# A change to a kernel

A Trainium2 kernel in raw Bass. Each change is traced through the code before it is run; then its result is given, and at the end why.

## The inputs

From the reference program:

~~~python
D_MODEL = 1024
BATCH = 1
SEQ = 256
DEPTH = 1
DEC_BATCH = 1
DEC_SEQ = 2048
PAST_LEN = 128
ATT_HEADS = 8
KV_HEADS = 2
HEAD_DIM = 64
GQA_GROUP = ATT_HEADS // KV_HEADS
ATT_W = ATT_HEADS * HEAD_DIM
WINDOW = 128
BLOCK = 128
N_BUCKETS = 32
MAX_DIST = 128
HY_CH = D_MODEL - ATT_W
SHORT_K = 3
FILTER_HIDDEN = 64
N_BANDS = 16
POS_DIM = 1 + 2 * N_BANDS
FAST_DECAY_PCT = 0.3
SLOW_DECAY_PCT = 1.5
DECAY_TARGET = 1e-2
IN_W = 3 * HY_CH + (ATT_HEADS + 2 * KV_HEADS) * HEAD_DIM
D_FF = -(-8 * D_MODEL // (3 * 256)) * 256
EPS = 1e-6
kernel_name = "hymba_style_hyena_window_gqa_encoder"
_drawn_inputs = setup_inputs
def setup_inputs(seed: int = 0) -> dict:
    key = jax.random.key(seed)
    ks = jax.random.split(key, 24)
    nrm = lambda k, shape, s: jax.random.normal(k, shape, jnp.float32) * s
    return {
        "x_prompt": nrm(ks[0], (BATCH, SEQ, D_MODEL), 1.0),
        "x_sample": nrm(ks[1], (DEC_BATCH, DEC_SEQ, D_MODEL), 1.0),
        "norm1": 1.0 + nrm(ks[2], (DEPTH, D_MODEL), 0.02),
        "w_in": nrm(ks[3], (DEPTH, D_MODEL, IN_W), D_MODEL ** -0.5),
        "conv_w": nrm(ks[4], (DEPTH, SHORT_K, 3 * HY_CH), SHORT_K ** -0.5),
        "conv_b": nrm(ks[5], (DEPTH, 3 * HY_CH), 0.02),
        "f_w1": nrm(ks[6], (DEPTH, POS_DIM, FILTER_HIDDEN), POS_DIM ** -0.5),
        "f_b1": nrm(ks[7], (DEPTH, FILTER_HIDDEN), 0.02),
        "f_freq": 1.0 + nrm(ks[8], (DEPTH, FILTER_HIDDEN), 0.02),
        "f_w2": nrm(ks[9], (DEPTH, FILTER_HIDDEN, FILTER_HIDDEN), FILTER_HIDDEN ** -0.5),
        "f_b2": nrm(ks[10], (DEPTH, FILTER_HIDDEN), 0.02),
        "f_w3": nrm(ks[11], (DEPTH, FILTER_HIDDEN, 2 * HY_CH), FILTER_HIDDEN ** -0.5),
        "hy_skip": nrm(ks[12], (DEPTH, HY_CH), 1.0),
        "q_gain": 1.0 + nrm(ks[13], (DEPTH, HEAD_DIM), 0.02),
        "k_gain": 1.0 + nrm(ks[14], (DEPTH, HEAD_DIM), 0.02),
        "sink": nrm(ks[15], (DEPTH, ATT_HEADS), 0.5),
        "rel_bias": nrm(ks[16], (N_BUCKETS, ATT_HEADS), 0.5),
        "hy_gain": 1.0 + nrm(ks[17], (DEPTH, HY_CH), 0.02),
        "at_gain": 1.0 + nrm(ks[18], (DEPTH, ATT_W), 0.02),
        "w_out": nrm(ks[19], (DEPTH, D_MODEL, D_MODEL), D_MODEL ** -0.5),
        "norm2": 1.0 + nrm(ks[20], (DEPTH, D_MODEL), 0.02),
        "w_gate_up": nrm(ks[21], (DEPTH, D_MODEL, 2 * D_FF), D_MODEL ** -0.5),
        "w_down": nrm(ks[22], (DEPTH, D_FF, D_MODEL), D_FF ** -0.5),
    }
def setup_inputs(seed=0):
    import zlib
    import numpy as np
    out = dict(_drawn_inputs(seed))
    spreads = {}
    factors = {'conv_b': 3.008,
     'f_b1': 3.137,
     'f_freq': 5.406,
     'f_b2': 2.736,
     'q_gain': 5.386,
     'k_gain': 5.625,
     'sink': 8.0,
     'hy_gain': 5.013,
     'at_gain': 5.449,
     'norm2': 5.226}
    for name, (base, spread) in spreads.items():
        noise = np.random.default_rng([zlib.crc32(name.encode()), seed]).standard_normal(out[name].shape)
        drawn = base * np.exp(spread * noise) if base else spread * noise
        out[name] = __import__('jax').numpy.asarray(drawn.astype(out[name].dtype))
    for name, factor in factors.items():
        out[name] = (out[name] * factor).astype(out[name].dtype)
    return out
~~~

## The kernel

This version passes the check below. Parts that the changes do not touch are left out, as marked.

~~~python
import math
from contextlib import ExitStack
import concourse.bass as bass
from concourse import mybir
P = 128
D = 1024
KT = D // P
LS, LP = 2048, 256
T = LS + LP
NTT = T // P
CH = 384
NCH = T // CH
HY = 512
CT = HY // P
HEADS, KVH, HD = 8, 2, 64
FF = 2816
# ... lines 17 to 27 left out
SB0 = 16512
# ... lines 29 to 61 left out
def triple(pe, out, still, moving, start, stop):
    pe.matmul(out, still[0], moving[0], start=start, stop=False)
    pe.matmul(out, still[0], moving[1], start=False, stop=False)
    return pe.matmul(out, still[1], moving[0], start=False, stop=stop)
# ... lines 66 to 89 left out
def front(nc, ctx, early, x, w_in, norm1, conv, gains, block_ones, ident_in, z, f_w1, f_w2, f_w3, f_cols, skip, decay, fwd, inv, p_fwd, p_inv, dft16,
          rel_bias, onehot, flip, row_dram, u_rows, y_rows, x0_dram, qk_dram, k2_dram, v2_dram, f_dram, kp_dram, k_dram, a_dram, z_dram):
    NG, ROUNDS = 3, 6
    GT = NTT // NG
    WD = GT * P + 4
# ... lines 95 to 140 left out
    def oc_free(engine, m):
        if m >= 2:
            g, at = (m - 2) // 10, (m - 2) % 10
# ... lines 144 to 218 left out
    xhi = pr.sb("xhi", [P, KT, WD], F32R)
    xlo = pr.sb("xlo", [P, KT, WD], F32R)
    raw = pr.sb("raw", [P, 2, KT, P])
    whi = pr.sb("whi", [P, 2, KT, P], F32R)
    wlo = pr.sb("wlo", [P, 2, KT, P], F32R)
# ... lines 224 to 267 left out
    uhi = ur.sb("uhi", [P, 2, HY], F32R)
    ulo = ur.sb("ulo", [P, 2, HY], F32R)
# ... lines 270 to 318 left out
    raw_in, w_high, w_low = r.sems("raw_in", 2), r.sem("w_high"), r.sem("w_low")
# ... lines 320 to 419 left out
    def sync(sp):
        def bring_x(n):
            if n >= 5:
                sp.wait_ge(x_turned, 2 * last_turn(n - 5) + 2)
            t = n % NTT
            sp.dma_start(xs[:, n % 5, :], x[t * P:(t + 1) * P, :]).then_inc(x_in[n % 5], 16)
        def bring_w(n):
            if n >= 2:
                sp.wait_ge(w_low, n - 1)
            pieces = columns(n)
            if len(pieces) == 1:
                col = pieces[0][0]
                for k in (0, 4):
                    sp.dma_start(raw[:, n % 2, k:k + 4, :], w_in[:, k:k + 4, col:col + P]).then_inc(raw_in[n % 2], 16)
            for col, size, to in pieces if len(pieces) > 1 else ():
                sp.dma_start(raw[:, n % 2, :, to:to + size], w_in[:, :, col:col + size]).then_inc(raw_in[n % 2], 16)
# ... lines 436 to 584 left out
    def gpsimd(pool):
# ... lines 586 to 590 left out
        def wave(half, layer):
            if half == 0:
                if layer == 0:
                    pool.wait_ge(f_consts, 16 * 7)
                    pool.tensor_tensor(w3[0:64, 0, :], w3in[0:64, 0, :], w3in[0:64, 1, :], ALU.add).then_inc(w3_sum, 1)
                    pool.tensor_tensor(w3[0:64, 1, :], w3in[0:64, 0, :], w3in[0:64, 1, :], ALU.subtract).then_inc(w3_sum, 1)
# ... lines 597 to 604 left out
            pool.tensor_scalar(w, a, 0.15915494309189535, ROUNDER, ALU.mult, ALU.add).then_inc(wrapped[1], 1)
            pool.wait_ge(wrapped[1], n + 1)
            pool.tensor_scalar(w, w, -ROUNDER, None, ALU.add).then_inc(wrapped[1], 1)
        def wave_mid(half, layer):
# ... lines 609 to 611 left out
            part = feat[0:64, NTT // 2:NTT, :].rearrange("p a b -> p (a b)")
            pool.wait_ge(wrapped[1], n + 2)
            pool.tensor_scalar(part, w, -TWO_PI_HI, None, ALU.mult).then_inc(wrapped[1], 1)
            pool.wait_ge(wrapped[1], n + 3)
            pool.tensor_tensor(a, part, a, ALU.add).then_inc(wrapped[1], 1)
            pool.wait_ge(wrapped[1], n + 4)
            pool.tensor_scalar(part, w, -TWO_PI_LO, None, ALU.mult).then_inc(wrapped[1], 1)
            pool.wait_ge(wrapped[1], n + 5)
            pool.tensor_tensor(a, part, a, ALU.add).then_inc(wrapped[1], 1)
# ... lines 621 to 676 left out
        def product_step(j):
# ... lines 678 to 683 left out
            pool.tensor_tensor(yf[:, 0, :], pa[:, 0, :], pb[:, 1, :], ALU.subtract).then_inc(y_summed, 1)
            pool.tensor_tensor(yf[:, 1, :], pa[:, 1, :], pb[:, 0, :], ALU.add).then_inc(y_summed, 1)
# ... lines 686 to 724 left out
    def tensor(pe):
# ... lines 726 to 780 left out
        def first_half(rd, i, c):
# ... lines 782 to 786 left out
            if c == 0:
                pe.wait_ge(w_low, first_unit(rd) + i + 1)
# ... lines 789 to 858 left out
        def u_step(t):
# ... lines 860 to 864 left out
            for c in range(2):
# ... lines 866 to 868 left out
                triple(pe, gen[:, 2 * (t % 2) + c, :], (ut[:, t % 2, 0, o], ut[:, t % 2, 1, o]), (uhi[:, t % 2], ulo[:, t % 2]), True, True).then_inc(u_spectral, 1)
# ... lines 870 to 936 left out
    def scalar(act):
# ... lines 938 to 946 left out
        def weights(n):
# ... lines 948 to 950 left out
            act.copy(whi[:, n % 2], raw[:, n % 2]).then_inc(w_high, 1)
        def turn(rd, j):
            q = turn_number(rd, j)
            if rd and j < 2:
                act.wait_ge(unit_done, 2 * first_unit(rd) - 1)
                if j == 0 and rd != NG:
                    act.copy(xhi[:, :, 0:1], xhi[:, :, GT * P:GT * P + 1].bitcast(F32)).then_inc(edge_high, 1)
            elif rd:
                act.wait_ge(unit_done, 2 * first_unit(rd))
            for h in range(2):
                act.wait_ge(x_turned, 2 * q + h + 1)
                got = turned[:, h, :].rearrange("p (k c) -> p k c", k=4)
                if j == GT:
                    act.copy(xhi[:, 4 * h:4 * h + 4, GT * P + 1:GT * P + 2], got[:, :, 0:1]).then_inc(x_high, 1)
                else:
                    act.copy(xhi[:, 4 * h:4 * h + 4, place(rd, j):place(rd, j) + P], got).then_inc(x_high, 1)
        def u_turn(e):
            was = v_event(e - 3)
            if was is not None:
# ... lines 970 to 972 left out
                act.copy(kvst[:, 0, :], turned[:, c, 0:CH]).then_inc(v_high, 1)
# ... lines 974 to 979 left out
            act.copy(ust[:, m % 2], turned[:, m % 2, 0:CH].rearrange("p (j c) -> p j c", j=3)).then_inc(u_copied, 1)
# ... lines 981 to 985 left out
        def evict(rd, i, c):
# ... lines 987 to 1028 left out
            if i == 7:
# ... lines 1030 to 1036 left out
                act.copy(kvst[:, 0, :], oc[:, c, :]).then_inc(k_high, 1)
        def wave(half, layer):
            if half == 0 and layer == 0:
                act.wait_ge(w3_sum, 4)
                act.copy(w3hi[:], w3[:]).then_inc(w3_high, 1)
        def wave_end(half, layer):
# ... lines 1043 to 1053 left out
            act.copy(feat[64:128, t, 0:1], feat[0:64, t, 0:1]).then_inc(feat_first, 1)
# ... lines 1055 to 1057 left out
        def feature_high(t):
            if t >= 2:
                act.wait_ge(made, t - 1)
            act.copy(fhi[:, t % 2, :], feat[:, t, :]).then_inc(f_high, 1)
        def part_out(w):
# ... lines 1063 to 1065 left out
            act.copy(out[:, w % 2, 0, :], gen[:, 2, :]).then_inc(copied_a, 1)
        def made_step(t):
            if t:
# ... lines 1069 to 1071 left out
                act.copy(hhi[:, (t - 1) % 2], h[:]).then_inc(h_high, 1)
# ... lines 1073 to 1081 left out
        def eighth_high(n):
# ... lines 1083 to 1086 left out
            act.copy(sahi[:, n // 2 % 2, o], sa[:, n // 2 % 2, o]).then_inc(a_high, 1)
# ... lines 1088 to 1090 left out
        def eighth(t, c):
# ... lines 1092 to 1098 left out
            act.copy(sout[:, t % 2, 0, :], gen[:, 2 * (t % 2), :]).then_inc(out_a, 1)
        def u_part(t):
# ... lines 1101 to 1103 left out
            act.copy(uhi[:, t % 2], us[:, t % 2]).then_inc(u_high, 1)
        def first_u():
            u_part(0)
        def u_step(t):
# ... lines 1108 to 1113 left out
            act.copy(uo[:, t % 2, 0, :], gen[:, 2 * (t % 2), :]).then_inc(uo_re, 1)
        def octet_high(t):
# ... lines 1116 to 1118 left out
            act.copy(ahi[:, t % 2], ha[:, t % 2]).then_inc(ha_high, 1)
        def y_part(j):
# ... lines 1121 to 1126 left out
            act.copy(yhi[:, j % 2], yf[:]).then_inc(y_high, 1)
# ... lines 1128 to 1132 left out
        def return_step(j):
            if j == NJ - 2:
                y_part(NJ - 1)
            if j >= 1:
                o = j - 1
                for c in range(2):
# ... lines 1139 to 1141 left out
                    act.copy(zo[:, o % 2, c, :], gen[:, 2 + c, :]).then_inc(z_copied, 1)
        def z_part(t):
# ... lines 1144 to 1146 left out
            act.copy(zhi[:, t % 2], iz[:, t % 2]).then_inc(z_high, 1)
        def first_z():
            z_part(0)
        def z_step(t):
# ... lines 1151 to 1155 left out
            act.copy(rows[:, t % 2, :], gen[:, t % 2, :]).then_inc(rows_copied, 1)
# ... lines 1157 to 1163 left out
    def vector(dve):
# ... lines 1165 to 1171 left out
        def weights(n):
            dve.wait_ge(w_high, n + 1)
            dve.tensor_tensor(wlo[:, n % 2], raw[:, n % 2], whi[:, n % 2].bitcast(F32), ALU.subtract).then_inc(w_low, 1)
        def turn(rd, j):
            q = turn_number(rd, j)
            if rd and j == 0:
                dve.wait_ge(unit_done, 2 * first_unit(rd) - 1)
                if rd == NG:
                    dve.memset(xhi[:, :, 0:1].bitcast(F32), 0.0).then_inc(edge_low, 1)
                    dve.memset(xlo[:, :, 0:1].bitcast(F32), 0.0).then_inc(edge_low, 1)
                else:
                    dve.tensor_copy(xlo[:, :, 0:1], xlo[:, :, GT * P:GT * P + 1].bitcast(F32)).then_inc(edge_low, 1)
            if not peeks(rd) and j == 2:
                dve.wait_ge(unit_done, 2 * first_unit(rd))
                dve.memset(xhi[:, :, 4 * P + 1:4 * P + 2].bitcast(F32), 0.0).then_inc(edge_low, 1)
                dve.memset(xlo[:, :, 4 * P + 1:4 * P + 2].bitcast(F32), 0.0).then_inc(edge_low, 1)
            for h in range(2):
# ... lines 1189 to 1194 left out
                dve.tensor_tensor(xlo[:, 4 * h:4 * h + 4, o], got, xhi[:, 4 * h:4 * h + 4, o].bitcast(F32), ALU.subtract).then_inc(x_low, 1)
# ... lines 1196 to 1204 left out
        def evict(rd, i, c):
            if is_hyena(rd, i):
                j = hyena_number(rd, i, c)
                n = CH + 2 if split_chunk(rd, c) else CH
                typ, k, at = (i % 2, i // 2, i % 2) if rd < NG else (2, x0_tile(i), x0_tile(i) % 2)
                w, to = cw[:, typ, k, :], cx[:, at, c, 0:n]
                dve.wait_ge(centred, j + 1)
                dve.scalar_tensor_tensor(to, acc[:, c, 0:n], w[:, 0:1], to, ALU.mult, ALU.add).then_inc(tapped, 1)
                dve.wait_ge(tapped, j + 1)
                dve.scalar_tensor_tensor(to, acc[:, c, 2:2 + n], w[:, 2:3], to, ALU.mult, ALU.add).then_inc(hyena_out, 1)
            elif 10 * (rd - NG) < query_number(rd, i, c) <= 10 * (rd - NG + 1):
                finish(query_number(rd, i, c) - 1)
            if rd >= NG and i == 7:
                dve.wait_ge(k_high, 2 * (rd - NG) + c + 1)
                dve.tensor_tensor(kvst[:, 1, :], oc[:, c, :], kvst[:, 0, :].bitcast(F32), ALU.subtract).then_inc(k_low, 1)
        def u_turn(e):
            was = v_event(e - 3)
            if was is not None:
                g, c = was[0] - NG, was[1]
                dve.wait_ge(v_high, 2 * g + c + 1)
                dve.tensor_tensor(kvst[:, 1, :], turned[:, c, 0:CH], kvst[:, 0, :].bitcast(F32), ALU.subtract).then_inc(v_low, 1)
        def wave(half, layer):
# ... lines 1227 to 1234 left out
            dve.tensor_scalar(thirds(a), mlp, cols[:, 2 * layer:2 * layer + 1], cols[:, 1:2], ALU.add, ALU.mult).then_inc(phased, 1)
# ... lines 1236 to 1238 left out
            dve.tensor_scalar(w, a, 0.15915494309189535, ROUNDER, ALU.mult, ALU.add).then_inc(wrapped[0], 1)
            dve.wait_ge(wrapped[0], 4 * layer + 1)
            dve.tensor_scalar(w, w, -ROUNDER, None, ALU.add).then_inc(wrapped[0], 1)
        def wave_mid(half, layer):
# ... lines 1243 to 1245 left out
            if layer:
                dve.wait_ge(w3_high, 1)
                dve.tensor_tensor(w3lo[:], w3[:], w3hi[:].bitcast(F32), ALU.subtract).then_inc(w3_low, 1)
            dve.wait_ge(wrapped[0], 4 * layer + 2)
            dve.scalar_tensor_tensor(a, w, -TWO_PI_HI, a, ALU.mult, ALU.add).then_inc(wrapped[0], 1)
            dve.wait_ge(wrapped[0], 4 * layer + 3)
            dve.scalar_tensor_tensor(a, w, -TWO_PI_LO, a, ALU.mult, ALU.add).then_inc(wrapped[0], 1)
# ... lines 1253 to 1255 left out
        def feature_low(t):
            dve.wait_ge(f_high, t + 1)
            dve.tensor_tensor(flo[:, t % 2, :], feat[:, t, :], fhi[:, t % 2, :].bitcast(F32), ALU.subtract).then_inc(f_low, 1)
# ... lines 1259 to 1268 left out
        def weigh_step(t):
            if t:
                dve.wait_ge(h_high, t)
                dve.tensor_tensor(hlo[:, (t - 1) % 2], h[:], hhi[:, (t - 1) % 2].bitcast(F32), ALU.subtract).then_inc(h_low, 1)
# ... lines 1273 to 1287 left out
        def eighth_low(n):
            s, o = n // 2 % 2, slice(n % 2 * 2, n % 2 * 2 + 2)
            dve.wait_ge(a_high, n + 1)
            dve.tensor_tensor(salo[:, s, o], sa[:, s, o], sahi[:, s, o].bitcast(F32), ALU.subtract).then_inc(a_low, 1)
# ... lines 1292 to 1303 left out
        def u_part(t):
            dve.wait_ge(u_high, t + 1)
            dve.tensor_tensor(ulo[:, t % 2], us[:, t % 2], uhi[:, t % 2].bitcast(F32), ALU.subtract).then_inc(u_low, 1)
# ... lines 1307 to 1316 left out
        def octet_low(t):
            dve.wait_ge(ha_high, t + 1)
            dve.tensor_tensor(alo[:, t % 2], ha[:, t % 2], ahi[:, t % 2].bitcast(F32), ALU.subtract).then_inc(ha_low, 1)
        def y_part(j):
            dve.wait_ge(y_high, j + 1)
            dve.tensor_tensor(ylo[:, j % 2], yf[:], yhi[:, j % 2].bitcast(F32), ALU.subtract).then_inc(y_low, 1)
# ... lines 1323 to 1337 left out
        def z_part(t):
            dve.wait_ge(z_high, t + 1)
            dve.tensor_tensor(zlo[:, t % 2], iz[:, t % 2], zhi[:, t % 2].bitcast(F32), ALU.subtract).then_inc(z_low, 1)
# ... lines 1341 to 1353 left out
        for part in (xhi, xlo):
            dve.memset(part[:, :, 0:1].bitcast(F32), 0.0).then_inc(set_up, 1)
            dve.memset(part[:, :, WD - 2:WD].bitcast(F32), 0.0).then_inc(set_up, 1)
# ... lines 1357 to 1379 left out
def mixers(nc, ctx, middle, spare, carried, finished, settled, sink, w_hy, w_at, hy_gain, at_gain, qk_dram, k2_dram, v2_dram, y_rows, x0_dram, x, h_dram, norm2, xt_dram, used_up):
# ... lines 1381 to 1386 left out
        return P if n in (0, NS) else 0
# ... lines 1388 to 1417 left out
    whi, wlo = z1.sb("whi", [P, KT, D], F32R), z1.sb("wlo", [P, KT, D], F32R)
# ... lines 1419 to 1421 left out
    raw = hx = z2.sb("raw", [P, 2, D])
# ... lines 1423 to 1447 left out
    consts, gains_in, set_up, w_in, w_high, w_low = r.sem("consts"), r.sem("gains_in"), r.sem("set_up"), r.sems("w_in", 2), r.sem("w_high"), r.sem("w_low")
# ... lines 1449 to 1461 left out
    def sync(sp, ahead, later):
# ... lines 1463 to 1467 left out
        def bring_w(k):
            if k >= 2:
                sp.wait_ge(w_low, k - 1)
            sp.dma_start(raw[:, k % 2, :], (w_hy if k < CT else w_at)[:, k % CT, :]).then_inc(w_in[k % 2], 16)
# ... lines 1472 to 1478 left out
        def bring_h(t):
# ... lines 1480 to 1482 left out
            else:
                sp.wait_ge(w_low, KT - 1 + t)
# ... lines 1485 to 1519 left out
    def gpsimd(pool, ahead, later):
# ... lines 1521 to 1547 left out
        def hyena_low(t):
# ... lines 1549 to 1551 left out
            pool.tensor_tensor(ylo[:, t % 2, 0:CT], yp[:], yhi[:, t % 2, 0:CT].bitcast(F32), ALU.subtract).then_inc(yh_low, 1)
            pool.wait_ge(yh_low, t + 1)
        def attention_low(t):
# ... lines 1555 to 1557 left out
            pool.tensor_tensor(ylo[:, t % 2, CT:KT], ao[:, t % 2], yhi[:, t % 2, CT:KT].bitcast(F32), ALU.subtract).then_inc(ya_low, 1)
# ... lines 1559 to 1563 left out
            pool.tensor_tensor(sq2[:], parts[:, :, 0:2], parts[:, :, 2:4], ALU.add).then_inc(gathered, 1)
# ... lines 1565 to 1602 left out
    def tensor(pe, later):
        finished(pe)
        uses = []
        def bank(free_sem, free_at):
            n = len(uses)
            if n >= 2:
                pe.wait_ge(*uses[n - 2])
            uses.append((free_sem, free_at))
            return n % 2
        def score_head(n, h):
# ... lines 1613 to 1624 left out
            still, at = qs[:, n % 2, 2 * (h % 4) + h // 4, :], k0
            while at < k0 + nk:
# ... lines 1627 to 1630 left out
                at = end
# ... lines 1632 to 1642 left out
        def weigh_unit(n, i):
# ... lines 1644 to 1653 left out
            triple(pe, acc[:, half, :], (vs2[:, 0, t % 6, :], vs2[:, 1, t % 6, :]), (phi[:, u % 2, :], plo[:, u % 2, :]), kb == 0, kb == nk - 1).then_inc(weighted, 1)
# ... lines 1655 to 1683 left out
        def mix_step(t, step):
# ... lines 1685 to 1687 left out
            if step == 0:
                pe.wait_ge(yh_low, t + 1)
                pe.wait_ge(ya_low, t + 1)
                if t == 0:
                    pe.wait_ge(w_low, KT)
# ... lines 1693 to 1700 left out
        for n in range(NB + 2):
            for i in range(units(n)):
# ... lines 1703 to 1712 left out
                part = turn_at(n, i)
# ... lines 1714 to 1728 left out
    def scalar(act, ahead, later):
        finished(act)
        def q_part(n):
# ... lines 1732 to 1737 left out
            act.copy(qs[:, n % 2], q[:]).then_inc(q_high, 1)
# ... lines 1739 to 1747 left out
        def p_part(n, i):
# ... lines 1749 to 1752 left out
            act.copy(phi[:, u % 2, :], turn[:, b, :]).then_inc(p_high, 1)
        def out_half(n, half):
# ... lines 1755 to 1759 left out
            act.copy(ao[rows, n % 2], acc[rows, half, :].rearrange("p (j c) -> p j c", j=4)).then_inc(outed, 1)
        def denominators(n):
# ... lines 1762 to 1764 left out
            act.copy(rdt[:], turn[:, banks[("rd", n)], :].rearrange("p (j c) -> p j c", j=4)).then_inc(rd_copied, 1)
        def hyena_high(t):
# ... lines 1767 to 1769 left out
            act.copy(yhi[:, t % 2, 0:CT], yp[:]).then_inc(yh_high, 1)
# ... lines 1771 to 1773 left out
        def attention_high(t):
# ... lines 1775 to 1777 left out
            act.copy(yhi[:, t % 2, CT:KT], ao[:, t % 2]).then_inc(ya_high, 1)
# ... lines 1779 to 1794 left out
        def weight_high(k):
            act.wait_ge(w_in[k % 2], 16 * (k // 2) + 16)
            if k == 0:
                act.wait_ge(gains_in, 48)
            act.activation(whi[:, k, :], raw[:, k % 2, :], ACT.Identity, scale=gain[:, k:k + 1]).then_inc(w_high, 1)
# ... lines 1800 to 1840 left out
    def vector(dve, ahead, later):
        finished(dve)
        def q_part(n):
            lower = slice(64, 128)
            dve.wait_ge(q_high, n + 1)
            dve.tensor_tensor(qs[lower, n % 2], q[lower], qs[lower, n % 2].bitcast(F32), ALU.subtract).then_inc(q_low, 1)
        def bias_head(n, h):
# ... lines 1848 to 1853 left out
            dve.tensor_tensor_reduce(out=prob[:, hidx % 3, h % 4, 0:nk * P], in0=score[:, h % 2, 0:nk * P], in1=bias[:, h, o:o + nk * P], scale=1.0, scalar=-3e38,
                                     op0=ALU.add, op1=ALU.max, accum_out=stat[:, n % 2, 0, h:h + 1]).then_inc(biased, 1)
            if h % 4 == 3:
                a = slice(h - 3, h + 1)
# ... lines 1858 to 1861 left out
            if h == HEADS - 1:
                dve.wait_ge(negated, 2 * n + 2)
                dve.tensor_tensor(stat[:, n % 2, 3, :], sk[:], stat[:, n % 2, 1, :], ALU.add).then_inc(shifted, 1)
        def denominators(n):
            dve.wait_ge(sunk, n + 1)
            dve.wait_ge(raised, 8 * n + 8)
            dve.tensor_tensor(stat[:, n % 2, 4, :], stat[:, n % 2, 2, :], stat[:, n % 2, 3, :], ALU.add).then_inc(totalled, 1)
            dve.wait_ge(totalled, n + 1)
            dve.reciprocal(stat[:, n % 2, 5, :], stat[:, n % 2, 4, :]).then_inc(inverted, 1)
        def p_part(n, i):
            u, b = unit_base(n) + i, banks[("unit", n, i)]
            dve.wait_ge(p_high, u + 1)
            dve.tensor_tensor(plo[:, u % 2, :], turn[:, b, :], phi[:, u % 2, :].bitcast(F32), ALU.subtract).then_inc(p_low, 1)
# ... lines 1875 to 1886 left out
        def add(t, a):
            half, m = a // 2, a % 2
            o = slice(512 * half, 512 * half + 512)
# ... lines 1890 to 1892 left out
            dve.scalar_tensor_tensor(hx[:, t % 2, o], mix[:, a % 2, :], norms[:, t % 2, 2 + m:3 + m], hx[:, t % 2, o], ALU.mult, ALU.add).then_inc(added, 1)
# ... lines 1894 to 1904 left out
        def weight_low(k):
            dve.wait_ge(w_high, k + 1)
            dve.scalar_tensor_tensor(wlo[:, k, :], raw[:, k % 2, :], gain[:, k:k + 1], whi[:, k, :].bitcast(F32), ALU.mult, ALU.subtract).then_inc(w_low, 1)
# ... lines 1908 to 1915 left out
        for n in range(NB + 2):
            for i in range(units(n)):
# ... lines 1918 to 1925 left out
                if mixes(n):
                    for step in mix_steps(n, i):
                        if step % 4 == 3:
                            add(n - 2, step // 4)
# ... lines 1930 to 1934 left out
                part = turn_at(n, i)
                if part in (0, 1):
                    keep(n - 3, part)
# ... lines 1938 to 1942 left out
                if k is not None:
# ... lines 1944 to 1951 left out
    def count_banks():
# ... lines 1953 to 1964 left out
        for at, use in enumerate(order):
            banks[use] = at % 2
    count_banks()
    done = weighted, unit_base(NB), mixed, added, x_out, stored, x_kept, handed_on, outed, rooted, scaled2
    return r, (sync, gpsimd, tensor, scalar, vector), done
def swiglu(nc, ctx, spare, done, xt_dram, h_dram, w_gate_up, w_down, y):
    NG, GT = 3, NTT // 3
    NC = FT // 2
# ... lines 1973 to 1979 stand in the diff
    X_STEP = {x: at for at, (_, _, x) in enumerate(STEPS)}
    X_HIGH = {x: at + 1 for at, x in enumerate((B11, B21, T1, B22, T2, T3, T4))}
    X_LOW_DVE = {x: at + 1 for at, x in enumerate((B11, T1, T2, T4))}
    X_LOW_POOL = {x: at + 1 for at, x in enumerate((B21, T3, B22))}
    U2, V, C11, U3, C22, C21, C12 = range(1, 8)
    BLOCKS = {C11: (0, 0), C22: (1, 1), C21: (1, 0), C12: (0, 1)}
# ... lines 1986 to 1988 left out
    def at(name, shape, where, dt=F32):
        return Place(nc, "ff", where).sb(name, shape, dt)
    def pair(name, shape, where):
        return at(name, shape, where, F32R), at(name + "_raw", shape, where)
    QUAD = [P, 4, WT // 2]
    spots = {("lo", B11): 82048, ("lo", B21): 88192, ("lo", T3): 94336, ("lo", B22): 100480, ("lo", T1): 106624,
             ("lo", T2): 163520, ("hi", B11): 169664, ("hi", T1): 175808,
             ("hi", T2): 133248, ("lo", T4): 139392, ("hi", B21): 145536, ("hi", T3): 151680,
# ... lines 1997 to 2004 stand in the diff
    dhi = at("dhi", [P, 2, D], 116864, F32R)
    dlo, draw = pair("dlo", [P, 2, D], 125056)
    silu = {c: at(f"silu{n}", [P, WT // 2], where) for n, (c, where) in enumerate(((C11, 112768), (C22, 114304), (C21, 157824), (C12, 159360)))}
    r1, u2, v5 = (at(n, [P, WT // 2], 181952 + 1536 * i) for i, n in enumerate(("r1", "u2", "v5")))
    banks01, down23, banks45, down67 = (r.ps(n, [P, 2, 512]) for n in ("banks01", "down23", "banks45", "down67"))
    def bank(b):
        return (banks01, banks45)[b // 2][:, b % 2, 0:WT // 2]
# ... lines 2012 to 2014 left out
        i, half = BLOCKS[c]
        return of[:, i, half * (WT // 2):(half + 1) * (WT // 2)]
    multiplied, copied, combined, bent, tempered, a_high, a_low = (r.sem(n) for n in ("multiplied", "copied", "combined", "bent", "tempered", "a_high", "a_low"))
    w_in, w_summed, w_high, w_low = r.sems("w_in", 2), r.sem("w_summed"), r.sem("w_high"), r.sem("w_low")
# ... lines 2019 to 2023 left out
        return 7 * s + what
    def step_done(s, at):
        return 7 * s + at + 1
    def first_of(g):
        return 2 * NC * g
# ... lines 2029 to 2044 stand in the diff
            if x == B11:
                for s in range(2):
                    sp.wait_ge(x_out[s], 16 * (GT // 2) * (g + 1))
            half, tok = {B11: (0, 0), T3: (0, 1), B21: (1, 0), B22: (1, 1)}[x]
            o = WT * g + WT // 2 * tok
            sp.dma_start(xraw[x][:], xt_dram[4 * half:4 * half + 4, :, o:o + WT // 2].rearrange("k p t -> p k t")).then_inc(x_in[x], 16)
# ... lines 2051 to 2057 left out
            t = GT * g + j
            sp.wait_ge(h_out[t % 2], 16 * (t // 2 + 1))
            sp.dma_start(h[j][:], h_dram[t]).then_inc(h_in[j], 16)
        def store(g, j):
            sp.wait_ge(added, NV * NC * (g + 1) - NV + 2 * j + 2)
            sp.dma_start(y[GT * g + j], h[j][:]).then_inc(stored[j % 2], 16)
# ... lines 2064 to 2079 stand in the diff
                if q and c == 0:
                    for j in range(GT):
                        store(g - 1, j)
                    for i in range(2):
                        bring_d(q, i)
# ... lines 2085 to 2092 stand in the diff
                        sp.wait_ge(h_out[s], 8 * NTT)
                    for i in range(2):
                        bring_d(q, i)
                    for j in range(GT):
                        bring_h(g, j)
                if c:
# ... lines 2099 to 2109 stand in the diff
                store(NG - 1, j)
            for j in range(2):
                sp.wait_ge(stored[j], 16 * (GT // 2) * NG)
        return ahead, main
    def gpsimd(pool):
# ... lines 2115 to 2130 stand in the diff
            pool.wait_ge(x_summed, 3 * g + 1)
            pool.tensor_tensor(xraw[T3][:], xraw[B22][:], xraw[T3][:], ALU.subtract).then_inc(x_summed_too, 1)
            pool.wait_ge(x_summed_too, g + 1)
        def x_part(g, x):
            pool.wait_ge(x_high, 7 * g + X_HIGH[x])
            if x == B21:
# ... lines 2137 to 2139 left out
            pool.tensor_tensor(xlo[x][:], xraw[x][:], xhi[x][:].bitcast(F32), ALU.subtract).then_inc(x_low_too, 1)
# ... lines 2141 to 2146 left out
        def turn_over(g):
            x_sum(g)
            for x in (B21, T3, B22):
# ... lines 2150 to 2153 left out
        def main(close):
# ... lines 2155 to 2158 left out
            for q in range(NQ):
# ... lines 2160 to 2164 left out
                if q + 1 < NQ:
                    sums(2 * q + 2)
                for n, b in enumerate((C11, C22, C21, C12)):
                    temper(q, n, b)
        return ahead, main
    def tensor(pe):
        def run(s):
            q, p = s // 2, s % 2
            g, before = q // NC, s - 1
            for at, (b, w, x) in enumerate(STEPS):
                if at == 0:
                    pe.wait_ge(w_low, 2 * s + 1)
                if at == 1:
                    pe.wait_ge(w_low, 2 * s + 2)
                if s == first_of(g):
                    pe.wait_ge(x_counter(x), (4 if x in X_LOW_DVE else 3) * g + (X_LOW_DVE[x] if x in X_LOW_DVE else X_LOW_POOL[x]))
                if at < 4 and s:
                    pe.wait_ge(combined, after(before, (U3, C22, C21, C12)[at]))
                if at == 4:
                    pe.wait_ge(copied, s + 1)
# ... lines 2185 to 2191 stand in the diff
            for v in range(NV):
                j, half = v // 2, v % 2
                if v == 0:
                    pe.wait_ge(a_low, 4 * q + 3)
                if v == NV // 2:
                    pe.wait_ge(a_low, 4 * q + 4)
                at_least(pe, added, NV * q + v - 3)
                for i in range(2):
                    tok, o = slice(j * P, (j + 1) * P), slice(512 * half, 512 * half + 512)
                    last = triple(pe, down(v), (ahi[:, i, tok], alo[:, i, tok]), (dhi[:, i, o], dlo[:, i, o]), i == 0, i == 1)
                last.then_inc(lowered, 1)
        def main(close):
            pe.wait_ge(outed, 2 * NTT)
            pe.wait_ge(rooted, NTT)
            for q in range(NQ):
# ... lines 2207 to 2217 left out
            lower(NQ - 1)
        return main
    def scalar(act):
        def copy_first(s):
            act.wait_ge(multiplied, step_done(s, 0))
            if s:
                act.wait_ge(combined, after(s - 1, C11))
            act.copy(r1[:], bank(0)).then_inc(copied, 1)
        def bend(q, c):
            act.wait_ge(combined, after(2 * q, c))
            act.activation(silu[c][:], silu[c][:], ACT.Silu).then_inc(bent, 1)
        def product_high(q, c):
            act.wait_ge(tempered, 4 * q + 1 + TURN[c])
            if c == C11:
                at_least(act, lowered, NV * q)
            act.copy(block(ahi, c), block(prod, c)).then_inc(a_high, 1)
# ... lines 2234 to 2246 stand in the diff
        def row_high(g, x):
            if x in (B11, B21, B22):
                act.wait_ge(x_in[x], 16 * g + 16)
            elif x == T3:
                act.wait_ge(x_summed_too, g + 1)
            else:
                act.wait_ge(x_summed, 3 * g + (T1, T2, T4).index(x) + 1)
            act.copy(xhi[x][:], xraw[x][:]).then_inc(x_high, 1)
        def ahead():
            act.wait_ge(handed_on, 1)
            weight_high(0, 0)
            row_high(0, B11)
            weight_high(0, 1)
        def main(close):
            act.wait_ge(mixed, 4 * NTT)
            for x in (B21, T1, B22, T2, T3, T4):
                row_high(0, x)
            for q in range(NQ):
                g, c = q // NC, q % NC
                if c == 0 and q:
                    for x in (T1, B22, T2, T3, T4):
# ... lines 2268 to 2282 left out
                if c and q + 1 < NQ:
# ... lines 2284 to 2286 left out
                if c == NC - 1 and g < NG - 1:
                    row_high(g + 1, B11)
# ... lines 2289 to 2294 left out
                if c == NC - 1 and g < NG - 1:
                    row_high(g + 1, B21)
# ... lines 2297 to 2299 left out
    def vector(dve):
        def second(s):
            dve.wait_ge(copied, s + 1)
            dve.wait_ge(multiplied, step_done(s, 2))
            dve.tensor_tensor(u2[:], r1[:], bank(2), ALU.add).then_inc(combined, 1)
            dve.wait_ge(combined, after(s, U2))
            dve.tensor_tensor(v5[:], u2[:], bank(1), ALU.add).then_inc(combined, 1)
        def third(s):
            dve.wait_ge(multiplied, step_done(s, 4))
            dve.wait_ge(combined, after(s, V))
            dve.tensor_tensor(u2[:], u2[:], bank(0), ALU.add).then_inc(combined, 1)
        def corner(s, c):
# ... lines 2312 to 2314 left out
            else:
                dve.wait_ge(multiplied, step_done(s, {C11: 3, C21: 5, C12: 6}[c]))
            if p == 0 and q:
                dve.wait_ge(tempered, 4 * (q - 1) + 1 + TURN[c])
            if p:
                at_least(dve, lowered, NV * q)
            to = block(prod, c) if p else silu[c][:]
            one, b = {C11: (r1, 3), C22: (u2, 1), C21: (u2, 2), C12: (v5, 3)}[c]
            dve.tensor_tensor(to, one[:], bank(b), ALU.add).then_inc(combined, 1)
        def product_low(q, c):
# ... lines 2325 to 2334 stand in the diff
        def add(q, v):
            j, half = v // 2, v % 2
            o = slice(512 * half, 512 * half + 512)
            if q % NC == 0 and half == 0:
                dve.wait_ge(h_in[j], 16 * (q // NC) + 16)
            dve.wait_ge(lowered, NV * q + v + 1)
            dve.tensor_tensor(h[j][:, o], h[j][:, o], down(v), ALU.add).then_inc(added, 1)
        def row_sum(g, x):
# ... lines 2343 to 2345 left out
            for need in ((B11, T3), (B22,), (B21,))[n]:
                dve.wait_ge(x_in[need], 16 * g + 16)
            one, other = ((T3, B11), (B22, T1), (B21, T2))[n]
            dve.tensor_tensor(xraw[x][:], xraw[one][:], xraw[other][:], ALU.subtract).then_inc(x_summed, 1)
        def row_low(g, x):
            dve.wait_ge(x_high, 7 * g + X_HIGH[x])
            if x != T4:
                dve.wait_ge(x_summed, 3 * g + (1, 2, 3)[(B11, T1, T2).index(x)])
            dve.tensor_tensor(xlo[x][:], xraw[x][:], xhi[x][:].bitcast(F32), ALU.subtract).then_inc(x_low, 1)
        def ahead():
# ... lines 2356 to 2358 left out
            row_low(0, B11)
            row_sum(0, T2)
            weight_low(0, 1)
        def main(close, keep_row):
# ... lines 2363 to 2367 left out
            for q in range(NQ):
                g, c = q // NC, q % NC
                if c == 0 and q:
                    row_sum(g, T1)
                    add(q - 1, 0)
                    add(q - 1, 1)
                    row_sum(g, T2)
                    row_sum(g, T4)
                    add(q - 1, 2)
                    add(q - 1, 3)
                    for n, x in enumerate((B11, T1, T2, T4)):
                        row_low(g, x)
                        add(q - 1, 4 + 2 * n)
                        add(q - 1, 5 + 2 * n)
# ... lines 2382 to 2395 left out
                if c:
                    for v in range(NV):
                        add(q - 1, v)
# ... lines 2399 to 2402 left out
                if c and q + 1 < NQ:
# ... lines 2404 to 2408 left out
                if c and q + 1 < NQ:
# ... lines 2410 to 2422 left out
            for v in range(NV):
                add(NQ - 1, v)
        return ahead, main
    return sync, gpsimd, tensor, scalar, vector
def build(nc, given, y):
    g = given
    w_in = g["w_in"].rearrange("(k p) c -> p k c", p=P)
# ... lines 2430 to 2435 left out
    with ExitStack() as ctx:
        with ExitStack() as early:
            front_sems, spare, front_on, carried, finished, settled = front(
                nc, ctx, early, g["x"], w_in, g["norm1"], g["conv"], g["gains"], g["t_block_ones"], g["t_ident"], g["t_z"], g["f_w1"], g["f_w2"], g["f_w3"],
# ... lines 2440 to 2446 left out
        ff_on = swiglu(nc, ctx, used_up, done, xt_dram, h_dram, g["w_gate_up"].rearrange("(k p) c -> p k c", p=P), g["w_down"].rearrange("(f p) c -> p f c", p=P),
# ... lines 2448 to 2547 left out
~~~

## The check

Each version is built for the chip and then run in the instruction-level simulator with its race detector on. The run must end, and the outputs must be finite and agree with the reference within bounds. A version can fail by a data race, a semaphore race, a deadlock, NaN or inf, wrong values, a read of memory that it has not written, or a refusal by the build. The simulator fills memory that was never written with NaN and refuses most reads of bytes that still belong to an earlier tile.

## Change 1, to the kernel above

~~~diff
--- before.py
+++ after.py
@@ -1973,7 +1973,7 @@
     NQ = NG * NC
     NV = 2 * GT
     WT = GT * P
-    A11, A12, A22, S3, S1, S2, S4 = range(7)
+    A12, A22, A11, S3, S1, S2, S4 = range(7)
     B11, B21, B22, T3, T1, T2, T4 = range(7)
     STEPS = ((0, A11, B11), (1, S1, T1), (2, S2, T2), (3, A12, B21), (0, S3, T3), (2, A22, T4), (3, S4, B22))
     W_STEP = {w: at for at, (_, w, _) in enumerate(STEPS)}
@@ -1997,8 +1997,8 @@
              ("hi", B22): 69760, ("hi", T4): 75904}
     xhi = [at(f"xhi{x}", QUAD, spots["hi", x], F32R) for x in range(7)]
     xlo, xraw = zip(*(pair(f"xlo{x}", QUAD, spots["lo", x]) for x in range(7)))
-    whi = [at("ghi", [P, 7, 4, P], 186560, F32R), at("uhi", [P, 7, 4, P], SB0, F32R)]
-    wlo, wraw = zip(pair("glo", [P, 7, 4, P], 186560 + 14336), pair("ulo", [P, 7, 4, P], SB0 + 14336))
+    whi = [at("ghi", [P, 4, 7, P], 186560, F32R), at("uhi", [P, 4, 7, P], SB0, F32R)]
+    wlo, wraw = zip(pair("glo", [P, 4, 7, P], 186560 + 14336), pair("ulo", [P, 4, 7, P], SB0 + 14336))
     h = [at(f"h{j}", [P, D], (45184, 49280, 53376, 215232, 219328, 223424)[j]) for j in range(GT)]
     ahi = at("ahi", [P, 2, WT], 57472, F32R)
     alo, prod = pair("alo", [P, 2, WT], 63616)
@@ -2029,16 +2029,16 @@
     def x_counter(x):
         return x_low if x in X_LOW_DVE else x_low_too
     def sync(sp):
-        def bring_w(s, w):
+        def bring_w(s, half):
             q, p = s // 2, s % 2
             c = q % NC
             if s >= 2:
-                sp.wait_ge(multiplied, step_done(s - 2, W_STEP[w]))
+                sp.wait_ge(multiplied, step_done(s - 2, W_STEP[(S3, A22)[half]]))
             else:
                 at_least(sp, mixed, 4 * NTT * p)
-            i, half = {A11: (0, 0), A12: (0, 1), S3: (1, 0), A22: (1, 1)}[w]
-            col = FF * p + (2 * c + i) * P
-            sp.dma_start(wraw[p][:, w], w_gate_up[:, 4 * half:4 * half + 4, col:col + P]).then_inc(w_in[p], 16)
+            col = FF * p + 2 * c * P
+            sp.dma_start(wraw[p][:, :, 2 - 2 * half:4 - 2 * half].rearrange("p k i c -> p k (i c)"),
+                         w_gate_up[:, 4 * half:4 * half + 4, col:col + 2 * P]).then_inc(w_in[p], 16)
         def bring_x(g, x):
             if g:
                 sp.wait_ge(multiplied, step_done(first_of(g) - 1, X_STEP[x]))
@@ -2064,16 +2064,15 @@
         def ahead():
             sp.wait_ge(handed_on, 1)
             sp.wait_ge(weighted, all_weighted)
-            for w in (A11, S3, A22):
-                bring_w(0, w)
+            for half in range(2):
+                bring_w(0, half)
             for x in (B11, T3):
                 bring_x(0, x)
-            bring_w(0, A12)
             for x in (B22, B21):
                 bring_x(0, x)
         def main(close):
-            for w in (A11, S3, A22, A12):
-                bring_w(1, w)
+            for half in range(2):
+                bring_w(1, half)
             close()
             for q in range(NQ):
                 g, c = q // NC, q % NC
@@ -2085,8 +2084,8 @@
                     for j in range(GT):
                         bring_h(g, j)
                 if q + 1 < NQ:
-                    for w in (A11, A12, S3, A22):
-                        bring_w(2 * q + 2, w)
+                    for half in range(2):
+                        bring_w(2 * q + 2, half)
                 if q == 0:
                     for s in range(2):
                         sp.wait_ge(x_out[s], 8 * NTT)
@@ -2099,11 +2098,15 @@
                     for i in range(2):
                         bring_d(q, i)
                 turning = c == NC - 1 and g < NG - 1
-                for w, x in ((A11, B11), (A12, B21), (S3, T3), (A22, None)):
-                    if turning and x is not None:
-                        bring_x(g + 1, x)
-                    if q + 1 < NQ:
-                        bring_w(2 * q + 3, w)
+                if turning:
+                    bring_x(g + 1, B11)
+                    bring_x(g + 1, B21)
+                if q + 1 < NQ:
+                    bring_w(2 * q + 3, 0)
+                if turning:
+                    bring_x(g + 1, T3)
+                if q + 1 < NQ:
+                    bring_w(2 * q + 3, 1)
                 if turning:
                     bring_x(g + 1, B22)
             for j in range(GT):
@@ -2115,16 +2118,16 @@
         def sums(s):
             q, p = s // 2, s % 2
             raw = wraw[p]
-            pool.wait_ge(w_in[p], 64 * (q + 1))
+            pool.wait_ge(w_in[p], 32 * (q + 1))
             if s >= 2:
                 pool.wait_ge(multiplied, step_done(s - 2, 6))
-            pool.tensor_tensor(raw[:, S1], raw[:, S3], raw[:, A22], ALU.add).then_inc(w_summed, 1)
+            pool.tensor_tensor(raw[:, :, S1], raw[:, :, S3], raw[:, :, A22], ALU.add).then_inc(w_summed, 1)
             pool.wait_ge(w_summed, 4 * s + 1)
-            pool.tensor_tensor(raw[:, S2], raw[:, S1], raw[:, A11], ALU.subtract).then_inc(w_summed, 1)
+            pool.tensor_tensor(raw[:, :, S2], raw[:, :, S1], raw[:, :, A11], ALU.subtract).then_inc(w_summed, 1)
             pool.wait_ge(w_summed, 4 * s + 2)
-            pool.tensor_tensor(raw[:, S3], raw[:, A11], raw[:, S3], ALU.subtract).then_inc(w_summed, 1)
+            pool.tensor_tensor(raw[:, :, S3], raw[:, :, A11], raw[:, :, S3], ALU.subtract).then_inc(w_summed, 1)
             pool.wait_ge(w_summed, 4 * s + 3)
-            pool.tensor_tensor(raw[:, S4], raw[:, A12], raw[:, S2], ALU.subtract).then_inc(w_summed, 1)
+            pool.tensor_tensor(raw[:, :, S4], raw[:, :, A12], raw[:, :, S2], ALU.subtract).then_inc(w_summed, 1)
             pool.wait_ge(w_summed, 4 * s + 4)
         def x_sum(g):
             pool.wait_ge(x_in[B22], 16 * g + 16)
@@ -2185,7 +2188,7 @@
                 if at > 4:
                     pe.wait_ge(combined, after(s, U2 if at == 5 else C11))
                 for k in range(4):
-                    last = triple(pe, bank(b), (whi[p][:, w, k, :], wlo[p][:, w, k, :]), (xhi[x][:, k, :], xlo[x][:, k, :]), k == 0, k == 3)
+                    last = triple(pe, bank(b), (whi[p][:, k, w, :], wlo[p][:, k, w, :]), (xhi[x][:, k, :], xlo[x][:, k, :]), k == 0, k == 3)
                 last.then_inc(multiplied, 1)
         def lower(q):
             pe.wait_ge(d_low, 2 * q + 2)
@@ -2234,13 +2237,13 @@
         def weight_high(s, part):
             q, p = s // 2, s % 2
             if part == 0:
-                act.wait_ge(w_in[p], 64 * (q + 1))
+                act.wait_ge(w_in[p], 32 * (q + 1))
                 if s >= 2:
                     act.wait_ge(multiplied, step_done(s - 2, 5))
-                act.copy(whi[p][:, 0:3], wraw[p][:, 0:3]).then_inc(w_high, 1)
+                act.copy(whi[p][:, :, 0:2], wraw[p][:, :, 0:2]).then_inc(w_high, 1)
             else:
                 act.wait_ge(w_summed, 4 * s + 4)
-                act.copy(whi[p][:, 3:7], wraw[p][:, 3:7]).then_inc(w_high, 1)
+                act.copy(whi[p][:, :, 2:7], wraw[p][:, :, 2:7]).then_inc(w_high, 1)
         def down_high(q, i):
             act.wait_ge(d_in[i], 16 * (q + 1))
             act.copy(dhi[:, i, :], draw[:, i, :]).then_inc(d_high, 1)
@@ -2325,10 +2328,10 @@
             dve.wait_ge(a_high, 4 * q + 1 + TURN[c])
             dve.tensor_tensor(block(alo, c), block(prod, c), block(ahi, c).bitcast(F32), ALU.subtract).then_inc(a_low, 1)
         def weight_low(s, part):
-            p, o = s % 2, slice(0, 3) if part == 0 else slice(3, 7)
+            p, o = s % 2, slice(0, 2) if part == 0 else slice(2, 7)
             dve.wait_ge(w_high, 2 * s + 1 + part)
             dve.wait_ge(w_summed, 4 * s + 4)
-            dve.tensor_tensor(wlo[p][:, o], wraw[p][:, o], whi[p][:, o].bitcast(F32), ALU.subtract).then_inc(w_low, 1)
+            dve.tensor_tensor(wlo[p][:, :, o], wraw[p][:, :, o], whi[p][:, :, o].bitcast(F32), ALU.subtract).then_inc(w_low, 1)
         def down_low(q, i):
             dve.wait_ge(d_high, 2 * q + i + 1)
             dve.tensor_tensor(dlo[:, i, :], draw[:, i, :], dhi[:, i, :].bitcast(F32), ALU.subtract).then_inc(d_low, 1)
~~~

### Trace

1. The hunks in the diff's order.
 - Index names: `A12, A22, A11, S3, S1, S2, S4 = range(7)`, so A12=0, A22=1, A11=2, S3=3, S1=4, S2=5, S4=6.
 - `whi`, `wlo`, `wraw` go from `[P, 7, 4, P]` to `[P, 4, 7, P]` at the same addresses.
 - `bring_w(s, half)` issues two DMAs per weight set instead of four, on `w_in[p]`.
 - `ahead`, the head of `main`, and the steady loop of `sync` issue halves. At a turn the order of x and w loads shifts.
 - Pool `sums`: the wait goes from 64 to 32 per q, with new indexing.
 - PE `run`: indexing `[:, k, w, :]`.
 - ACT `weight_high`: part 0 goes from slots 0:3 to 0:2, part 1 from 3:7 to 2:7, and the wait is 32.
 - DVE `weight_low`: the same split, 0:2 and 2:7.

2. Space. One weight set is 4*7*128*4 = 14336 bytes per partition, as before. `glo` at 186560+14336 and `ulo` at SB0+14336 still abut their high parts. Nothing grows.

3. Do the two DMAs put the right blocks in the right slots? For half 0 the destination slice is 2:4, that is A11 and S3, and the source is k 0:4, columns `col` to `col+2P`. The old table had A11=(0,0) and S3=(1,0), so i=0 goes to slot 2 and i=1 to slot 3. For half 1 the slice is 0:2, A12 and A22, old (0,1) and (1,1). Both match. `(i c)` merges two adjacent 128-element blocks into one 256-element run, and dim 0 remains the partition. The column start `FF*p + 2*c*P` equals the old value at i=0. This closes.

4. Counts on `w_in[p]`. Each s adds 2*16 = 32. For s=0 and s=1 (q=0) the wait is 32; for s=2 (q=1, p=0) it is 64. The Trainium skill's DMA page warns that two DMAs in flight on one semaphore make intermediate values meaningless. Here each wait asks for the full total of all DMAs issued so far on that parity. The next pair is held by `multiplied` of run s-2, which itself follows the wait. This closes.

5. May a DMA overwrite `wraw`, which shares bytes with `wlo`, too early? STEPS uses A11 at 0, A12 at 3, S3 at 4, A22 at 5. Half 0 waits for `step_done(s-2, 4)`, covering A11 and S3. Half 1 waits for step 5, covering A12 and A22. Before those matmuls all ACT, Pool and DVE readers of the slots must be done: `weight_low` waits `w_summed` at 4s+4 and a `w_high` count. By step 4 the PE has passed its `w_low` wait of 2s+2. This closes.

6. Can the new order at a turn deadlock? SP issues B11 (step 0), B21 (step 3), half 0 (step 4), T3 (step 4), half 1 (step 5), B22 (step 6). The steps never decrease, and all belong to run 2q+1, which needs none of these loads. No cycle appears among the printed lines.

7. Pool sums. S1 = S3 + A22, S2 = S1 - A11, S3 = A11 - S3 in place, S4 = A12 - S2. The names are unchanged, and each op waits on the one before. Pool waits for step 6 of run s-2 before writing S1, S2, S4. Operands are SBUF with identical strides. Is the in-place S3 seen early by ACT? Part 0 of `weight_high` reads slots 0:2 only, A12 and A22, which Pool never writes. Part 1 waits for `w_summed` 4s+4. This closes.

8. WAR on `whi`. Part 0 writes slots 0 and 1 after step 5 of run s-2; A12 was read at 3 and A22 at 5. Part 1 writes slots 2:7 after Pool's last sum, which follows step 6. This closes.

9. Does the PE wait for the part that holds the weight it reads? The first entry of STEPS is `(0, A11, B11)`. In `run`, `if at == 0: pe.wait_ge(w_low, 2 * s + 1)`, and only `if at == 1: pe.wait_ge(w_low, 2 * s + 2)`. The DVE increments `w_low` once per part: for s=0, part 0 makes it 1 and part 1 makes it 2. Before the change part 0 was slots 0:3 with A11=0, so 2s+1 covered A11. Now part 0 is slots 0:2, A12 and A22. A11 is slot 2 and is written by part 1: `whi[p][:, :, 2:7]` by ACT and `wlo[p][:, :, 2:7]` by DVE. At s=0, step 0 the wait for 1 passes after slots 0 and 1 only, while the matmul reads `whi[0][:, k, 2, :]` and `wlo[0][:, k, 2, :]`.

10. Does another wait cover it at s=0? The x wait asks for `x_low` of 1 for B11. DVE `ahead` issues `row_low(0, B11)`, `row_sum(0, T2)`, then `weight_low(0, 1)`, so B11's increment precedes part 1. ACT likewise issues `row_high(0, B11)` before `weight_high(0, 1)`. Neither covers slot 2. PE `main` also waits for `outed` and `rooted`. Their place relative to the DVE's `ahead` is in left-out lines, so an indirect order there is possible but not printed.

11. Later runs. Step 0 for s >= 1 also waits `combined` at `after(s - 1, U3)`. The DVE is strict FIFO, so if `weight_low(s, 1)` stands before `third(s - 1)` in its program, part 1 is covered by accident. The calls lie in left-out lines 2382 to 2422. For s=2q+2, part 1 depends on Pool sums that start only after step 6 of run 2q. Passing needs this accidental order in every iteration and also at s=0. The only semaphore meant to guard A11 no longer does.

12. What would the failure look like? At s=0 slot 2 of `whi` has no value from this phase, and `wlo` slot 2 shares its bytes with the raw block the DVE is about to replace in place. The PE read and the DVE and ACT writes have no printed edge. The race detector reports this as two unordered accesses, ahead of any comparison of values. No count is short, so nothing hangs.

13. Weighing. The layout, the DMA slices, the 32-counts, the Pool sums and the SP order all hold. The fault is the regrouping: A11 moved from part 0 to part 1, while PE step 0 still waits for part 0 only. Left-out placements could mask it, which keeps some chance of a pass. The forecast is a data race on the A11 slot of `whi`/`wlo` between PE step 0 and the part 1 writes of ACT and DVE.

Verdict before the run: it fails with a data race (chance of passing: 25 in 100).

### Result

The version failed with a data race.

~~~text
RaceCondition: Single-core race (core 0)
READ(ff_ghi_174) without proper synchronization with prior op WRITE(ff_ghi_174) which is Activation instruction #1149, but this READ is only synchronized with Activation instructions through #1148.
Prior Instruction I-24320 : ACT TensorCopy wait:S[hy_masked]>=4 out=[dt.float32r@ff_ghi_174_set+256:[[3584, 128], [896, 4], [1, 640]]] in=[dt.float32@ff_glo_raw_177_set+256:[[3584, 128], [896, 4], [1, 640]]]  update:S[hy_kv_stored]++1
Current Instruction I-12282 :  PE Matmult wait:S[hy_y_low]>=1 out=[dt.float32@ff_banks01_set:[[1024, 128], [1, 384]]] in=[dt.float32r@ff_xhi0_153_set:[[1536, 128], [1, 384]], dt.float32r@ff_ghi_174_set+256:[[3584, 128], [1, 128]]] start_tensor_calc=True stop_tensor_calc=False tile_size=(128, 128) tile_position=(0, 0) 
~~~

## Trying a fix

Step 9 found this fault. Offset 256 in `ff_ghi_174` is slot 2, A11; the ACT write #1149 of 640 elements per row is part 1, slots 2:7. The PE reads A11 with `ff_xhi0_153`, ordered only through #1148. A11 must return to part 0, as slots 0:3.

~~~diff
--- before.py
+++ after.py
@@ -2241,8 +2241,8 @@
                 if s >= 2:
                     act.wait_ge(multiplied, step_done(s - 2, 5))
-                act.copy(whi[p][:, :, 0:2], wraw[p][:, :, 0:2]).then_inc(w_high, 1)
+                act.copy(whi[p][:, :, 0:3], wraw[p][:, :, 0:3]).then_inc(w_high, 1)
             else:
                 act.wait_ge(w_summed, 4 * s + 4)
-                act.copy(whi[p][:, :, 2:7], wraw[p][:, :, 2:7]).then_inc(w_high, 1)
+                act.copy(whi[p][:, :, 3:7], wraw[p][:, :, 3:7]).then_inc(w_high, 1)
         def down_high(q, i):
             act.wait_ge(d_in[i], 16 * (q + 1))
@@ -2329,5 +2329,5 @@
             dve.tensor_tensor(block(alo, c), block(prod, c), block(ahi, c).bitcast(F32), ALU.subtract).then_inc(a_low, 1)
         def weight_low(s, part):
-            p, o = s % 2, slice(0, 2) if part == 0 else slice(2, 7)
+            p, o = s % 2, slice(0, 3) if part == 0 else slice(3, 7)
             dve.wait_ge(w_high, 2 * s + 1 + part)
             dve.wait_ge(w_summed, 4 * s + 4)
~~~

Slots 0:3 are A12, A22 and A11, none of which Pool writes, so part 0 may copy them once the loads land. The PE's `2 * s + 1` then covers A11, and `2 * s + 2` covers the sums. Part 0's wait for step 5 of run s-2 lies past A11's read at step 0. No count or address changes. The remaining risk is a second fault at the handover of memory from the earlier phase, in left-out lines. Chance of passing: 88 in 100.

The patched version passed the check.

The run confirms that counting A11's copies in part 0 gives PE step 0 the order it lacked; no second fault showed in the simulator, and the patched version was not run on a chip. The patch cures the fault. It gives up only the change's 0:2 split of the copies; the two loads, the layout and the PE waits stay as the change left them. The ACT and DVE slices were tested together, not alone. The try says that A11 must return to part 0; that is one way, and a PE wait for `2 * s + 2` at step 0 would also count A11's copies.

## Why change 1 failed

A read on another engine must be ordered after the producer of its bytes, by a wait that counts the producer or through a chain of other waits; the rule comes from the code and the message. Before the change A11 was slot 0, inside part 0, so the count `2 * s + 1` at step 0 covered it. The Trainium skill's architecture overview says that engines synchronize only through semaphores, so a chip has the same missing order; wrong data there is possible, and was not run.

The trace in hindsight. The forecast was right, by the right cause, and step 9 decided it. Steps 10 and 11 left open whether left-out lines supplied an order by accident; for the reported pair the message shows that they did not. Step 12 named the ACT write as one side of the race, which the message confirms; the DVE write of `wlo` is not named. Step 5 holds: the DMAs wait for steps 4 and 5, and by step 4 the PE has passed its `w_low` wait of 2s+2. That argument does not reach step 0, which step 9 treats. Steps 3 and 4 hold too: the patched version keeps those loads and counts and passes.

To carry over. When slots are renumbered or regrouped between two partial copies, map each consumer's first read to the part that now writes its slot, and check that the wait before it counts that part, or that other waits order the read after it.
